# A change to a kernel

A Trainium2 kernel in Tile. Each change is traced through the code before it is run; then its result is given, and at the end why.

## The inputs

From the reference program:

~~~python
D_MODEL = 2048
BATCH = 1
SEQ = 256
DEPTH = 2
N_MIXERS = 2
N_MLSTM = (DEPTH + 1) // 2
N_GDN = DEPTH // 2
CHUNK = 64
EPS = 1e-6
ML_H = 4
ML_DV = D_MODEL // ML_H
ML_DQK = ML_DV // 2
GATE_SOFTCAP = 15.0
GK_H = 16
GV_H = 32
GD_K = 128
GD_V = 128
CONV_K = 4
MEM_LEN = 256
XA_H = 4
XA_DH = 128
D_FF = 4 * D_MODEL
ML_SPLITS = np.cumsum([ML_H * ML_DQK, ML_H * ML_DQK, ML_H * ML_DV, ML_H * ML_DV, ML_H]).tolist()
ML_IN = 2 * ML_H * ML_DQK + 2 * ML_H * ML_DV + 2 * ML_H
GDN_QKV = 2 * GK_H * GD_K + GV_H * GD_V
GDN_SPLITS = np.cumsum([GDN_QKV, GV_H * GD_V, GV_H]).tolist()
GDN_IN = GDN_QKV + GV_H * GD_V + 2 * GV_H
kernel_name = "hybrid_mlstm_gdn_memxattn_sandwich"
_drawn_inputs = setup_inputs
def setup_inputs(seed: int = 0) -> dict:
    key = jax.random.key(seed)
    ks = jax.random.split(key, 24)
    f32 = jnp.float32
    def nrm(k, shape, fan_in):
        return jax.random.normal(k, shape, f32) * (fan_in ** -0.5)
    def gain(k, shape):
        return 1.0 + 0.02 * jax.random.normal(k, shape, f32)
    dt = jnp.exp(jax.random.uniform(ks[20], (N_GDN, GV_H), f32) * (math.log(0.1) - math.log(0.001)) + math.log(0.001))
    return {
        "x": jax.random.normal(ks[0], (BATCH, SEQ, D_MODEL), f32),
        "mem": jax.random.normal(ks[1], (BATCH, MEM_LEN, D_MODEL), f32),
        "norm_g": gain(ks[2], (DEPTH, 6, D_MODEL)),
        "mem_norm_g": gain(ks[3], (D_MODEL,)),
        "w_mem_kv": nrm(ks[4], (D_MODEL, 2 * XA_H * XA_DH), D_MODEL),
        "w_xq": nrm(ks[5], (DEPTH, D_MODEL, XA_H * XA_DH), D_MODEL),
        "w_xo": nrm(ks[6], (DEPTH, XA_H * XA_DH, D_MODEL), XA_H * XA_DH),
        "w_up": nrm(ks[7], (DEPTH, D_MODEL, D_FF), D_MODEL),
        "w_down": nrm(ks[8], (DEPTH, D_FF, D_MODEL), D_FF),
        "mlstm_w_in": nrm(ks[9], (N_MLSTM, D_MODEL, ML_IN), D_MODEL),
        "mlstm_b_gates": jnp.concatenate([0.1 * jax.random.normal(ks[10], (N_MLSTM, ML_H), f32),
                                          3.0 + 3.0 * jax.random.uniform(ks[11], (N_MLSTM, ML_H), f32)], axis=-1),
        "mlstm_head_g": gain(ks[12], (N_MLSTM, ML_H * ML_DV)),
        "mlstm_w_out": nrm(ks[13], (N_MLSTM, ML_H * ML_DV, D_MODEL), ML_H * ML_DV),
        "gdn_w_in": nrm(ks[14], (N_GDN, D_MODEL, GDN_IN), D_MODEL),
        "gdn_conv_w": nrm(ks[15], (N_GDN, CONV_K, GDN_QKV), CONV_K),
        "gdn_a_log": jnp.log(jax.random.uniform(ks[16], (N_GDN, GV_H), f32, 1.0, 16.0)),
        "gdn_dt_bias": dt + jnp.log(-jnp.expm1(-dt)),
        "gdn_norm_g": gain(ks[17], (N_GDN, GD_V)),
        "gdn_w_out": nrm(ks[18], (N_GDN, GV_H * GD_V, D_MODEL), GV_H * GD_V),
    }
def setup_inputs(seed=0):
    import zlib
    import numpy as np
    out = dict(_drawn_inputs(seed))
    spreads = {}
    factors = {}
    for name, (base, spread) in spreads.items():
        noise = np.random.default_rng([zlib.crc32(name.encode()), seed]).standard_normal(out[name].shape)
        drawn = base * np.exp(spread * noise) if base else spread * noise
        out[name] = __import__('jax').numpy.asarray(drawn.astype(out[name].dtype))
    for name, factor in factors.items():
        out[name] = (out[name] * factor).astype(out[name].dtype)
    return out
~~~

## The kernel

This version passes the check below. Parts that the changes do not touch are left out, as marked.

~~~python
from contextlib import ExitStack
import concourse.bass as bass
from concourse import mybir
from concourse.masks import make_identity
from concourse._compat import with_exitstack
F32 = mybir.dt.float32
F32R = mybir.dt.float32r
AF = mybir.ActivationFunctionType
ALU = mybir.AluOpType
AX = mybir.AxisListType
PSUM = bass.MemoryType.PSUM
P = 128
T = 256
D = 2048
KB = D // P
UK = 4
UN = 512
EPS = 1e-6
ML_H, ML_DQK, ML_DV = 4, 256, 512
CAP = 15.0
GV_H, GK_H = 32, 16
GDN_QKV, GDN_Z = 8192, 4096
XA_H, XA_DH = 4, 128
D_FF = 8192
NQ = 8
FQ = D_FF // NQ
FK = FQ // P
FULL = (0, 2, 4)
URGENT = 200
COL_MEM, COL_HEAD, COL_GDN, COL_CONV = 192, 208, 224, 256
SOLVE_FROM = 6
class Weights:
    def __init__(self, tc, ctx, ahead, bufs):
        self.nc, self.tc = tc.nc, tc
        self.raw = ctx.enter_context(tc.tile_pool(name="wraw", bufs=bufs[0]))
        self.hi = ctx.enter_context(tc.tile_pool(name="whi", bufs=bufs[1]))
        self.lo = ctx.enter_context(tc.tile_pool(name="wlo", bufs=bufs[2]))
        self.plan, self.ready, self.ahead, self.done, self.taken = [], [], ahead, 0, 0
        self.first, self.splits, self.n_pair = 0, None, 0
    def add(self, key, w, k0, kn, n0, nn, tall=False):
        kk, un = (kn, P) if tall else (UK * P, UN)
        for n in range(n0, n0 + nn, un):
            w_n = min(un, n0 + nn - n)
            for k in range(k0, k0 + kn, kk):
                self.plan.append((key, w[k : min(k + kk, k0 + kn), n : n + w_n], None))
    def add_pair(self, key, w, k0, n0, parts):
        src = w[k0 : k0 + 2 * P, n0 : n0 + 2 * UN]
        self.plan += [(key, src, part) for part in parts]
    def begin_pair(self, key, src, part):
        nc, i = self.nc, self.done
        nf = 4 if part else 3
        if part == 0:
            self.n_pair += 1
            raw = self.rawp.tile([P, UK, UN], F32, tag=f"xs{self.n_pair % 2}", name=f"rawp{i}")
# ... lines 55 to 59 left out
        raw, sums = self.rows, self.sums
        hi, lo = [], []
        def split():
            ht = self.hi.tile([P, UK, UN], F32R, tag="hi", name=f"hi{i}")
            lt = self.lo.tile([P, UK, UN], F32R, tag="lo", name=f"lo{i}")
# ... lines 65 to 74 left out
            t = self.tsum.tile([P, UK, UN], F32, tag="tsum", name=f"tsum{i}")
# ... lines 76 to 86 left out
    def begin(self, place=None):
# ... lines 88 to 96 left out
        hi, lo, tiles, halves = [], [], [], []
        def take_tiles():
            if place:
                for j in range(kb):
                    for to, t in zip((hi, lo), place(j)):
                        to.append(t)
                return
            tiles.append(self.hi.tile([P, kb, un], F32R, tag="hi", name=f"hi{i}"))
            tiles.append(self.lo.tile([P, kb, un], F32R, tag="lo", name=f"lo{i}"))
            for to, t in zip((hi, lo), tiles):
                to += [t[:, j, :] for j in range(kb)]
        hb = kb // 2
        for k0 in range(0, kb, hb):
            raw = self.raw.tile([P, hb, un], F32, tag="raw", name=f"raw{i}_{k0}")
# ... lines 111 to 135 left out
    def prefetch(self, n):
        while self.done < min(len(self.plan), self.taken + n):
            for half in self.begin():
                with self.tc.high_priority(offset=self.first):
                    ins = half()
                if self.splits is not None and ins:
                    self.splits.append(ins[1])
    def take(self, key, ahead=None):
        self.prefetch(ahead or self.ahead)
        k, hi, lo, kb, n = self.ready[self.taken]
        assert k == key, (k, key)
        self.ready[self.taken] = None
        self.taken += 1
        return hi, lo, kb, n
@with_exitstack
def trunk(ctx: ExitStack, tc, x, mem, norm_g, mem_norm_g, w_mem_kv, w_xq, w_xo, w_up, w_down,
# ... lines 152 to 154 left out
    V, S, G, PE = nc.vector, nc.scalar, nc.gpsimd, nc.tensor
    const = ctx.enter_context(tc.tile_pool(name="const", bufs=1))
    ws = Weights(tc, ctx, ahead=3, bufs=(4, 3, 3))
    ws.rawp = const
    acts = ctx.enter_context(tc.tile_pool(name="acts", bufs=1))
    tmp = ctx.enter_context(tc.tile_pool(name="tmp", bufs=2))
    small = ctx.enter_context(tc.tile_pool(name="small", bufs=2))
    ps = ctx.enter_context(tc.tile_pool(name="ps", bufs=1, space=PSUM))
# ... lines 163 to 198 left out
    ident = const.tile([P, P], F32, name="ident")
    make_identity(nc, ident)
    ones = const.tile([P, P], F32, name="ones")
    G.memset(ones, 1.0)
    warm = const.tile([P, 1], F32, name="warm")
    eps_t = const.tile([P, 1], F32, name="eps_t")
    G.memset(eps_t, EPS)
    def mask(m, op, mult):
        G.memset(m, 1.0)
        G.affine_select(out=m, in_=m, compare_op=op, fill=0.0, base=0, pattern=[[mult, P]], channel_multiplier=-mult)
        return m
    masks, tri_gt = const.tile([P, 2, P], F32, name="masks"), const.tile([P, P], F32, name="tri_gt")
    tri_lt, tri_le = mask(masks[:, 0, :], ALU.is_gt, 1), mask(masks[:, 1, :], ALU.is_ge, 1)
    mask(tri_gt, ALU.is_gt, -1)
    def behind(ins, *others):
        for o in others:
            tc.add_manual_dep(ins.ins, o.ins.name, mybir.DependencyInfo(
                mybir.DependencyClass.NoSync, mybir.DependencyReason.DATA), reason="issue order")
    cols = const.tile([P, 512], F32, name="cols")
    rows = acts.tile([P, 4, P], F32, tag="h15", name="rows")
    mrows = small.tile([KB, P], F32, tag="mrows", bufs=1, name="mrows")
# ... lines 220 to 222 left out
    bg = const.tile([P, 8], F32, name="bg")
# ... lines 224 to 226 left out
    def gain(l, s, kb):
        c = (l * 6 + s) * 16 + kb
        return cols[:, c : c + 1]
    def psum(name):
        return ps.tile([P, 512], F32, tag="ps", bufs=3, name=name)
    def acc(name):
        return ps.tile([P, 512], F32, tag="acc", bufs=5, name=name)
    def t256(name, bufs=4):
        return tmp.tile([P, T], F32, tag="t256", bufs=bufs, name=name)
# ... lines 236 to 249 left out
    class Rms:
        def __init__(self, name, n=4):
            self.ss, self.name, self.n = small.tile([P, 2, n], F32, tag=f"ss{n}{name}", name="ss" + name), name, n
        def add(self, src, t, c):
            if self.n == 4:
                junk = tmp.tile([P, 512], F32, tag="pair", bufs=3, name="junk")
            else:
                junk = acts.tile([P, 1024], F32, tag="y0", name="junk")
            return S.activation(junk, src, AF.Square, accum_out=self.ss[:, t, c : c + 1])
        def sums(self):
            r = small.tile([P, 2], F32, tag="s" + self.name, name="s" + self.name)
            V.tensor_reduce(r, self.ss, AX.X, ALU.add)
            return r
        def rstd(self):
            r = self.sums()
            rsqrt(r, r, 1.0 / D, eps_t)
            return r
    def split_into(dst, src, scale=None):
        if scale is None:
            a = S.copy(dst[:, 0:T], src)
            return a, V.tensor_tensor(dst[:, T:], src, dst[:, 0:T], ALU.subtract)
        a = S.activation(dst[:, 0:T], src, AF.Copy, scale=scale)
        return a, V.scalar_tensor_tensor(dst[:, T:], src, scale, dst[:, 0:T], ALU.mult, ALU.subtract)
    def add_square(sums, src, first, eng):
        if first:
            S.activation(sums, src, AF.Square)
        else:
            sq = t256("sq")
            S.activation(sq, src, AF.Square)
            eng.tensor_tensor(sums, sums, sq, ALU.add)
    def token_sums(parts, name):
        p_ = psum(name)
        for i, s_ in enumerate(parts):
            for t in range(2):
                PE.matmul(p_[:, 2 * t : 2 * t + 2], s_[:, t * P : (t + 1) * P], ones[:, 0:2], start=(i == 0 and t == 0),
                          stop=(i == len(parts) - 1), skip_group_check=True)
        return p_[:, 0:4:2]
    def rsqrt(dst, src, scale, bias):
        S.activation(dst, src, AF.Sqrt, bias=bias, scale=scale)
        V.reciprocal(dst, dst)
    def spread(dst, col0, col1):
        for t, c in enumerate((col0, col1)):
            PE.matmul(dst[:, t * P : (t + 1) * P], c.to_broadcast([P, P]), ident, start=True, stop=True)
    class Bank:
        def __init__(self, t, wide):
            self.t, self.wide = t, wide
    def extra_unit(tag, t0):
        def place(j):
            if not isinstance(tag, str):
                return [tag.tile([P, 384], F32R, name=f"xw{i}{j}") for i in range(2)]
            return [acts.tile([P, UN], F32R, tag=f"{tag}{t0 + 4 * i + j}", name=f"xw{tag}{i}{j}") for i in range(2)]
        return ws.begin(place)
# ... lines 302 to 382 left out
    def prod_few(key, srcs):
        hi, _, nk, n = ws.take(key)
        a = acc(key)
        for k in range(nk):
            PE.matmul(a[: 2 * n], hi[k][:, : 2 * n], srcs[k][:, :], start=(k == 0), stop=(k == nk - 1))
        d = join(Bank(a, True), key, 2 * n)
        two = small.tile([2 * n, n], F32, tag="two" + key, bufs=1, name="two" + key)
        V.tensor_tensor(two, ident[: 2 * n, 0:n], ident[: 2 * n, n : 2 * n], ALU.add)
        p_ = psum(key + "p")
        for t in range(2):
            PE.matmul(p_[:, t * n : (t + 1) * n], d[: 2 * n, t * P : (t + 1) * P], two, start=True, stop=True)
        return p_[:, 0 : 2 * n].rearrange("p (t n) -> p t n", t=2)
    def prod_tok(key, srcs, n_ch, evac, after=None, post=None, start=None, free=None, split=False):
# ... lines 396 to 398 left out
        def fetch(i):
            c, k = steps[i]
            if k == 0:
                if start:
                    start(c)
                for t in range(2):
                    accs[c, t] = acc(f"{key}{c}_{t}")
            units[i] = ws.take(key, 2 if i == 0 and nk == UK else None)
        def run(i, t, j0=0, j1=UK):
            c, k = steps[i]
            hi, lo, kb, n = units[i]
            a = accs[c, t]
            for j in range(j0, j1):
                kk = k + j
                sh, sl = srcs[kk][:, t * P : (t + 1) * P], srcs[kk][:, T + t * P : T + (t + 1) * P]
                PE.matmul(a, sh, hi[j], start=(kk == 0), stop=False)
                PE.matmul(a, sh, lo[j], start=False, stop=False)
                end[0] = PE.matmul(a, sl, hi[j], start=False, stop=(kk == nk - 1))
        def done(i, t):
            c, k = steps[i]
            if k + UK == nk:
                evac(c, t, accs[c, t])
# ... lines 421 to 472 left out
    def new_x():
        return [const.tile([P, D], F32, tag=f"xs{t}", name=f"xs{t}") for t in range(2)]
    xt, x_d = new_x(), tc.dram_tile([2, P, D], F32, name="x_d")
    class Chunk:
        def __init__(self, c):
            self.c = c
        def __getitem__(self, at):
            p, t, s_ = at
            lo = s_.start or 0
            hi = UN if s_.stop is None else s_.stop
            return xt[t][p, self.c * UN + lo : self.c * UN + hi]
    xk = [Chunk(c) for c in range(4)]
    def park():
        for t in range(2):
            nc.gpsimd.dma_start(x_d[t], xt[t])
    def unpark():
        xt[:] = new_x()
        for t in range(2):
            nc.gpsimd.dma_start(xt[t], x_d[t])
    def new_h(n=KB):
        return [acts.tile([P, 2 * T], F32R, tag=f"h{k}", name=f"h{k}") for k in range(n)]
    def new_u(n=KB):
        return [acts.tile([P, 2 * T], F32R, tag=f"u{k}", name=f"u{k}") for k in range(n)]
    def spread_sb(r, name):
        p_ = psum(name)
        spread(p_, r[:, 0:1], r[:, 1:2])
        b = acts.tile([P, T], F32, tag="rb", bufs=2, name="rb")
        S.copy(b, p_[:, 0:T])
        return b
    class Scales:
        def __init__(self, rstd, name):
            self.rstd, self.name, self.made = rstd, name, None
        def _make(self):
            if self.made is None:
                r = self.rstd()
                self.made = (r, spread_sb(r, self.name + "_rb"))
            return self.made
        tok = property(lambda self: self._make()[0])
        row = property(lambda self: self._make()[1])
    class Post:
        def __init__(self, l, s, nxt, bias=None, warm=False, early=False):
            self.l, self.s, self.nxt, self.bias, self.g, self.r = l, s, nxt, bias, {}, {}
            self.warm, self.added, self.last_a, self.last_v, self.first = warm, None, None, None, None
            self.y = [acts.tile([P, 2, 512], F32, tag=f"y{c}", name=f"y{c}") for c in range(4)]
            self.rms, self.pre, self.h = Rms("post"), {}, [None] * KB
            self.early, self.more, self.y3 = early, None, {}
            for ch in range(4 if early else 2):
                self.load_gain(ch)
        def load_gain(self, ch):
            if self.early:
                self.g[ch] = acts.tile([P, 512], F32, tag=f"u{12 + ch}", name=f"g{ch}")
            else:
                self.g[ch] = tmp.tile([P, 512], F32, tag="gain", name=f"g{ch}")
            src = norm_g[self.l : self.l + 1, self.s, ch * 512 : (ch + 1) * 512]
            (nc.gpsimd if self.early else nc.sync).dma_start(self.g[ch], src.to_broadcast([P, 512]))
        def add(self, ch, t, a, first):
            d = self.y[ch][:, t, :]
            return S.copy(d, a) if first else V.tensor_tensor(d, a, d, ALU.add)
        def take(self, ch, t, a, plus=False):
            d = self.y[ch][:, t, :]
# ... lines 533 to 538 left out
            if ch == 2:
                p_ = self.pre[t] = small.tile([P, 1], F32, tag=f"pre{t}", name="pre")
# ... lines 541 to 543 left out
            if ch == 3:
                r = self.r[t] = small.tile([P, 1], F32, tag=f"rpost{t}", name="rpost")
# ... lines 546 to 549 left out
                if not self.nxt:
                    self.y3[t] = tmp.tile([P, 512], F32, tag="pair", bufs=3, name="y3")
                    V.tensor_tensor(self.y3[t], a, self.g[ch], ALU.mult)
                    self.invert()
                    return
                self.late = lambda: V.tensor_tensor(d, a, self.g[ch], ALU.mult)
                if self.nxt and t == 0:
                    self.residual(0, 0)
                    self.first = self.residual(1, 0)
                    self.late()
                return
            self.later(V.tensor_tensor(d, a, self.g[ch], ALU.mult))
            if t == 1 and ch < 2 and not self.early:
                self.load_gain(ch + 2)
        def later(self, ins):
            if self.first:
                behind(ins, self.first)
        def residual(self, ch, t):
            x_, y_ = xk[ch][:, t, :], self.y3[t] if ch == 3 and self.y3 else self.y[ch][:, t, :]
            return V.scalar_tensor_tensor(x_, y_, self.r[t], x_, ALU.mult, ALU.add)
        def act(self, ins):
            if self.last_a and ins is not self.last_a:
                behind(ins, self.last_a)
            self.last_a = ins
        def vec(self, ins):
            if self.last_v and ins is not self.last_v:
                behind(ins, self.last_v)
            self.last_v = ins
        def half(self, ch, t):
            banks = [psum(f"lth{ch}") for _ in range(2)]
            for i in (0, 2, 1, 3):
                PE.transpose(banks[i // 2][:, i % 2 * P : (i % 2 + 1) * P], xk[ch][:, t, i * P : (i + 1) * P], ident)
            for i in (0, 2, 1, 3):
                kb = ch * 4 + i
                if t == 0:
                    self.h[kb] = acts.tile([P, 2 * T], F32R, tag=f"h{kb}", name=f"h{kb}")
                g_, d, s_ = gain(*self.nxt, kb), self.h[kb], banks[i // 2][:, i % 2 * P : (i % 2 + 1) * P]
                self.act(S.activation(d[:, t * P : (t + 1) * P], s_, AF.Copy, scale=g_))
                self.vec(V.scalar_tensor_tensor(d[:, T + t * P : T + (t + 1) * P], s_, g_, d[:, t * P : (t + 1) * P],
                                                ALU.mult, ALU.subtract))
        def both(self, ch):
            self.h[ch * 4 : ch * 4 + 4] = [acts.tile([P, 2 * T], F32R, tag=f"h{kb}", name=f"h{kb}")
                                           for kb in range(ch * 4, ch * 4 + 4)]
            for a, v in feed(xk[ch], ch, self.h, lambda k: gain(*self.nxt, k), every=True):
                self.act(a)
                self.vec(v)
        def square(self, half, t):
            self.act(self.x_rms.add(xt[t][:, half * 1024 : (half + 1) * 1024], t, half))
        def split(self, half):
            self.order(*half(self.order))
        def order(self, a, v):
            self.act(a)
            self.vec(v)
        def ahead(self):
            self.half(0, 0)
        def advance(self):
            if self.added:
                self.vec(self.added)
            self.half(1, 0)
            self.x_rms = Rms("x", 2)
            return self
        def between(self, i):
# ... lines 612 to 622 left out
            elif i == 2:
                self.vec(self.late())
                self.both(2)
                for t in range(2):
# ... lines 627 to 644 left out
    kv = kv_stack.enter_context(tc.tile_pool(name="kv", bufs=1))
    kmT = kv.tile([P, XA_H, T], F32, name="kmT")
    vm = kv.tile([P, 2, 512], F32, name="vm")
    mtok = [acts.tile([P, 2, 512], F32, tag=f"y{c}", name=f"mtok{c}") for c in range(4)]
    mrms, xrms = Rms("mem"), Rms("x")
    def load(dst, src, c):
        return nc.sync.dma_start(dst[c], src[0, :, c * 512 : (c + 1) * 512].rearrange("(t p) d -> p t d", p=P))
    def squares(rms, tok, c, after):
        for t in range(2):
            behind(rms.add(tok[c][:, t, :], t, c), after)
    first = []
    for c in range(4):
# ... lines 657 to 665 left out
    small_d(bg, mlstm_b_gates[0:1].to_broadcast([P, 8]))
    def warm_up(n, other=None):
        for _ in range(n):
            m = PE.matmul(idle[:, 0:P], ident, ones, start=True, stop=True)
            if other:
                behind(m, other)
        return m
    idle = acc("idle")
    warmed = warm_up(8)
    cps = psum("cps")
    behind(PE.transpose(cps[:, 0:KB], mrows, ident[:KB, :KB]), warmed)
    V.tensor_copy(cols[:, COL_MEM : COL_MEM + KB], cps[:, 0:KB])
    def columns(i0, i1):
        cps = psum("cps")
        for i in range(i0, i1):
            PE.transpose(cps[:, i * P : (i + 1) * P], rows[:, i, :], ident)
        V.tensor_copy(cols[:, i0 * P : i1 * P], cps[:, i0 * P : i1 * P])
    mh, h0 = new_u(), new_h(15)
    last = []
    def chain(a, v):
        if last:
            behind(a, last[0])
            behind(v, last[1])
        last[:] = a, v
    def load_x(c):
        behind(V.memset(xk[c][:1, 0, 0:1], 0.0), splits[2 * c + 5])
        for t in range(2):
            nc.sync.dma_start(xk[c][:, t, :], x[0, t * P : (t + 1) * P, c * 512 : (c + 1) * 512])
    def mem_chunk(c, other=None):
        banks = [psum(f"mtp{c}") for _ in range(2)]
        for i in range(4):
            for t in range(2):
                m = PE.transpose(banks[i % 2][:, i // 2 * T + t * P : i // 2 * T + (t + 1) * P],
                                 mtok[c][:, t, i * P : (i + 1) * P], ident)
                if other:
                    behind(m, other)
        for i in range(4):
            k = c * 4 + i
            chain(*split_into(mh[k], banks[i % 2][:, i // 2 * T : (i // 2 + 1) * T], cols[:, COL_MEM + k : COL_MEM + k + 1]))
            if i % 2:
                chain(*first.pop(0)())
                splits.append(last[1])
        return m
    def next_chunk(u, other):
        if u == 3:
            return None
        if u:
            squares(mrms, mtok, u - 1, last[0])
        if u < 2:
            first.extend(ws.begin())
        return mem_chunk(u + 1, other)
    splits = []
    ws.splits = splits
# ... lines 719 to 724 left out
    h0 += [acts.tile([P, 2 * T], F32R, tag="h15", name="h15")]
    def x_chunk(c):
        a = feed(xk[c], c, h0, lambda k: gain(0, 0, k))[0]
        if c < 2:
            load_x(c + 2)
            squares(mrms, mtok, c + 2, a)
        else:
            squares(xrms, xk, c - 2, a)
    rm = []
    def ev_vm(c, t, a):
        if t == 0:
            rm.append(mrms.rstd())
        S.activation(vm[:, t, :], a, AF.Copy, scale=rm[0][:, t : t + 1])
    prod_tok("v_m", mh, 1, ev_vm, after=x_chunk)
# ... lines 739 to 745 left out
    def x_rest(c):
        if todo:
            k, t = todo.pop(0)
            xrms.add(xk[k][:, t, :], t, k)
    def mlstm(sc, h, rms, before):
        rs = Scales(rms.rstd, "ml")
        qk = [acts.tile([P, 2, T], F32, tag=f"u{f}", name=f"qk{f}") for f in range(8)]
        def ev_q(f, a):
            d = join(a, "q")
            V.scalar_tensor_tensor(qk[f][:, 0, :], d, ML_DQK ** -0.5, rs.row, ALU.mult, ALU.mult)
        def ev_k(f, a):
            d = join(a, "k")
            V.tensor_tensor(qk[f][:, 1, :], d, rs.row, ALU.mult)
        prod_feat("q", h, 8, ev_q, before=before)
        prod_feat("k", h, 8, ev_k)
        gz = small.tile([P, 2, 8], F32, tag="gz", name="gz")
# ... lines 762 to 764 left out
        th = small.tile([P, 2, 8], F32, tag="gz2", name="th")
        S.activation(th, gz, AF.Tanh, scale=1.0 / CAP)
        ig, e, u, um, lf = (small.tile([P, 2, 4], F32, tag=f"mg{i}", name=f"mg{i}") for i in range(5))
# ... lines 768 to 776 left out
        for hd in range(ML_H):
            l0 = sc.tile([P, T], F32, tag="l0", name="l0")
            l1 = sc.tile([P, P], F32, tag="l1", name="l1")
# ... lines 780 to 787 left out
            dm = sc.tile([P, 3, P], F32, tag="dm", name="dm")
# ... lines 789 to 798 left out
            pm_ = sc.tile([P, 3, P], F32, tag="pm", bufs=4, name="pm")
            V.tensor_tensor(pm_, sp[:, 0:384].rearrange("p (b t) -> p b t", b=3), dm, ALU.mult)
            pm.append(pm_)
        dp = psum("dp")
        for hd in range(ML_H):
# ... lines 804 to 807 left out
        rd = sc.tile([P, 8], F32, tag="rd", bufs=1, name="rd")
        nd = sc.tile([P, 8], F32, tag="nd", bufs=1, name="nd")
# ... lines 810 to 814 left out
        num = [acts.tile([P, 4, T], F32, tag=f"y{k}", name=f"num{k}") for k in range(4)]
        def head_out(hd):
            hs = sc.tile([P, T], F32, tag="hs", name="hs")
            v = vs[hd]
            for f in range(4):
# ... lines 820 to 823 left out
                PE.matmul(np_[:, P:T], v[:, 1, c : c + P], pm[hd][:, 1, :], start=False, stop=True,
                          skip_group_check=True)
                S.copy(num[hd][:, f, :], np_[:, 0:T])
                add_square(hs, num[hd][:, f, :], f == 0, V)
            cb = sc.tile([P, 2], F32, tag="cb", name="cb")
# ... lines 829 to 839 left out
        def ev_v(c, t, a):
            if t == 0:
                vs[c] = sc.tile([P, 2, 512], F32, tag="v", name="v")
            S.activation(vs[c][:, t, :], a, AF.Copy, scale=rs.tok[:, t : t + 1])
            if t == 1:
                head_out(c)
        prod_tok("v", h, 4, ev_v)
        y = new_u()
        def ev_o(f, a):
            d = join(a, "o")
            V.tensor_tensor(d, d, rs.row, ALU.mult)
            S.activation(d, d, AF.Sigmoid)
            V.tensor_tensor(d, d, num[f // 4][:, f % 4, :], ALU.mult)
            split_into(y[f], d)
        prod_feat("o", h, KB, ev_o)
        return y, Post(0, 1, (0, 2))
    def out_proj(key, y, post, free, plus=False, more=None):
        post.more = more
        prod_tok(key, y, 4, lambda ch, t, a: post.take(ch, t, a, plus), post=post, free=free)
        return post.advance()
    def cross(sc, l, lead):
        h, rms = lead.h, lead.x_rms
        rs = small.tile([P, 2], F32, tag="rs", name="rs")
        kmT = sc.tile([P, XA_H, T], F32, bufs=1, name="kmT")
        nc.gpsimd.dma_start(kmT.rearrange("p h m -> p (h m)"), km_d)
        vm = sc.tile([P, 2, 512], F32, bufs=1, name="vm")
        nc.gpsimd.dma_start(vm.rearrange("p m d -> p (m d)"), vm_d)
        prs, sums, soft, then = [], [], [], {}
        def scales(c):
            if c == 3:
                rt = rms.rstd()
                V.tensor_scalar(rs, rt, XA_DH ** -0.5, None, ALU.mult)
                S.activation(warm, rt[:, 0:1], AF.Exp)
        def ev_q(f, b):
            qT = sc.tile([P, T], F32, tag="xq", name="xq")
# ... lines 875 to 879 left out
            mx = small.tile([P, 2], F32, tag="mx", name="mx")
            V.tensor_reduce(mx, sp.rearrange("p (t m) -> p t m", t=2), AX.X, ALU.max)
            V.scalar_tensor_tensor(mx, mx, -1.0, rs, ALU.mult, ALU.mult)
            pr = sc.tile([P, 2, T], F32, tag="pr", bufs=4, name="pr")
            sm = small.tile([P, 2], F32, tag="sm", name="sm")
            for t in range(2):
                a = S.activation(pr[:, t, :], sp[:, t * T : (t + 1) * T], AF.Exp, bias=mx[:, t : t + 1],
                                 scale=rs[:, t : t + 1], accum_out=sm[:, t : t + 1])
            sums.append(sm)
            V.reciprocal(sm, sm)
            for t in range(2):
                v = V.tensor_scalar(pr[:, t, :], pr[:, t, :], sm[:, t : t + 1], None, ALU.mult)
            prs.append(pr)
            soft.append((a, v))
        prod_feat("xq", h, XA_H - 1, ev_q, before=scales, lead=lead)
        o = new_u(XA_H)
        def attend(f):
            tp = psum("xt")
            for m in range(2):
                for t in range(2):
                    PE.transpose(tp[:, m * T + t * P : m * T + (t + 1) * P], prs[f][:, t, m * P : (m + 1) * P], ident)
            prT = sc.tile([P, 2, T], F32, tag="prT", name="prT")
            S.copy(prT, tp.rearrange("p (m t) -> p m t", m=2))
            op = psum("xop")
            for m in range(2):
                PE.matmul(op[:, 0:T], vm[:, m, f * P : (f + 1) * P], prT[:, m, :], start=(m == 0), stop=(m == 1))
            return split_into(o[f], op[:, 0:T])
        done = [attend(f) for f in range(XA_H - 1)]
        prod_tall("xq", h, 1, lambda f, a: ev_q(XA_H - 1, a), ahead=1, then=then)
        for halves, others in ((lead.units[1][1:], soft[0]), (ws.begin(), done[1])):
            for half in halves:
                for ins, other in zip(half(), others):
                    behind(ins, other)
        attend(XA_H - 1)
        S.sqrt(warm, sums[-1][:, 0:1])
        return out_proj("xo", o, Post(l, 3, (l, 4), warm=True, early=True), (("h", 8), ("u", 4)))
    def mlp_bias(rms):
        s2 = small.tile([P, 2], F32, tag="s2", name="s2")
        V.tensor_scalar(s2, rms.sums(), 1.0 / D, EPS, ALU.mult, ALU.add)
        V.scalar_tensor_tensor(s2, s2, EPS, s2, ALU.mult, ALU.mult)
        return s2
    class Half:
        made = 0
        def __init__(self, mp, par, combine):
            self.mp, self.combine, self.forms = mp, combine, []
            self.u = [acts.tile([P, 2 * T], F32R, tag=f"u{par * FK + k}", name=f"u{par * FK + k}") for k in range(FK)]
        def evac(self, f, b):
            if f % 4 == 0:
                self.full = self.mp.tile([P, 4, T], F32, tag="u32", bufs=2, name="u32")
            full, h_ = self.full[:, f % 4, :], t256("h_up")
            with tc.high_priority(offset=URGENT):
                S.copy(full, b.t[:, 0:T])
                S.copy(h_, b.t[:, T:])
            nc.gpsimd.dma_start(full, h_, accum_op=ALU.add)
            S.activation(full, full, AF.Relu)
            S.activation(full, full, AF.Square)
            split_into(self.u[f], full)
            if self.combine and f % 4 == 3:
                self.combos(f // 4)
        def combos(self, half):
            a = self.full.rearrange("p (j i) (t x) -> p j i t x", j=2, t=2)
            (a11, a21), (a12, a22) = ([a[:, :, i, t, :] for t in range(2)] for i in range(2))
            s_ = self.mp.tile([P, 4, 2, P], F32, tag="ssum", name="ssum")
            i = self.made % 3
            h_, l_ = (acts.tile([P, 4, 2, P], F32R, tag=f"y{2 + n}", name=f"s{n}") if i == 2 else
                      self.mp.tile([P, 4, 2, P], F32R, tag=f"s{n}{i}", name=f"s{n}") for n in range(2))
            Half.made += 1
            V.tensor_tensor(s_[:, 0], a21, a22, ALU.add)
            V.tensor_tensor(s_[:, 2], a11, a21, ALU.subtract)
            V.tensor_tensor(s_[:, 1], s_[:, 0], a11, ALU.subtract)
            V.tensor_tensor(s_[:, 3], a12, s_[:, 1], ALU.subtract)
            S.copy(h_, s_)
            V.tensor_tensor(l_, s_, h_, ALU.subtract)
            self.forms.append((h_, l_))
        def form(self, i, j):
            h_, l_ = self.forms[j // 2]
            return h_[:, i, j % 2, :], l_[:, i, j % 2, :]
        def block(self, k, t):
            u = self.u[k]
            return u[:, t * P : (t + 1) * P], u[:, T + t * P : T + (t + 1) * P]
    def mlp(l, lead):
        mp_stack = ExitStack()
        mp = ws.tsum = mp_stack.enter_context(tc.tile_pool(name="mp", bufs=1))
        h = lead.h
        cur = Half(mp, 0, True)
        def first_evac(f, b):
            cur.evac(f, b)
            if f == 3:
                for t in range(2):
                    S.copy(xt[t][:1, 0:1], xt[t][:1, 0:1])
                park()
        prod_feat("up", h, FK, first_evac, lead=lead)
        Half.made = 0
        sums_d = tc.dram_tile([15, P, 512], F32, name="sums_d")
        post, kept = None, None
        def store(i, n, st, first):
            nc.gpsimd.dma_start(sums_d[i : i + n].rearrange("a p n -> p a n"), st, **({} if first else dict(accum_op=ALU.add)))
        def keep(i, tiles, first, tag=None):
            n = len(tiles)
            if tag:
                st = acts.tile([P, 2, 512], F32, tag=tag, name="kept")
            else:
                st = tmp.tile([P, 1, 512], F32, tag="pair", bufs=3, name="kept")
            for q, b in enumerate(tiles):
                S.copy(st[:, q, :], b)
            store(i, n, st, first)
        def keep_group(g, banks, part, first):
            if kept:
                for i in ((0, 1, 2), (3, 4, 5, 6))[part]:
                    V.tensor_tensor(kept[i], banks[i], kept[i], ALU.add)
            elif part == 0:
                keep(7 * g, banks[:2], first, "y0")
                keep(7 * g + 2, banks[2:3], first)
            else:
                keep(7 * g + 3, banks[3:5], first, "y1")
                keep(7 * g + 5, banks[5:6], first)
                keep(7 * g + 6, banks[6:7], first)
        def fetch(g):
            c11, c21, c12, m5 = (post.y[2 * g + ch][:, t, :] for ch in range(2) for t in range(2))
            m1, m6, m7 = (tmp.tile([P, 512], F32, tag="pair", bufs=3, name=f"m{i}") for i in range(3))
            k_ = [m1, c11, c12, m5, m6, m7, c21]
            for i, d in enumerate(k_):
                nc.gpsimd.dma_start(d, sums_d[7 * g + i])
            return k_
        def combine(k_):
            m1, c11, c12, m5, m6, m7, c21 = k_
            for d, a, b, op in ((m6, m6, m1, ALU.add), (m7, m7, m6, ALU.add), (c11, c11, m1, ALU.add),
                                (c12, c12, m6, ALU.add), (c12, c12, m5, ALU.add), (m5, m5, m7, ALU.add),
                                (c21, m7, c21, ALU.subtract)):
                V.tensor_tensor(d, a, b, op)
        def keep_plain(ch, t, a, first):
            st = tmp.tile([P, 1, 512], F32, tag="pair", bufs=3, name="kept")
            if (ch, t) == (0, 1):
                S.activation(st[:, 0, :], a, AF.Copy, scale=-1.0)
            else:
                S.copy(st[:, 0, :], a)
            i = {(0, 0): 8, (1, 0): 9, (0, 1): 13, (1, 1): 14}[ch, t]
            store(i, 1, st, first and i == 14)
        for c in range(NQ - 1):
            nxt = Half(mp, (c + 1) % 2, c < NQ - 2)
            full, end = c in FULL, c == NQ - 2
            if end:
                post = Post(l, 5, (1, 0) if l == 0 else None)
                combine(fetch(1))
                d = post.y[3][:, 1, :]
                m = tmp.tile([P, 512], F32, tag="pair", bufs=3, name="m")
# ... lines 1026 to 1028 left out
            for f in range(FK):
# ... lines 1030 to 1035 left out
                nxt.evac(f, Bank(a, True))
                g, j, parts = (f // 4, f % 4, (0, 1)) if full else (0, f // 2, (f % 2,))
                if j == 0 and parts[0] == 0:
                    banks = [acc(f"m{i}") for i in range(5)] + [psum(f"m{i}") for i in range(5, 7)]
# ... lines 1040 to 1054 left out
            if end:
                combine(kept)
            if end:
                unpark()
            if not full:
                first = c == min(i for i in range(NQ) if i not in FULL)
# ... lines 1061 to 1068 left out
        def last(ch, t, a):
            post.take(ch, t, a, True)
            if ch == 3:
                for i in range(4):
                    post.residual(i, t)
                    (nc.sync if i % 2 else nc.scalar).dma_start(out[0, t * P : (t + 1) * P, i * 512 : (i + 1) * 512],
                                                                xk[i][:, t, :])
        prod_tok("down", u, 4, last, split=True)
    def softplus(z, n):
        a, e, u, m, r = (acts.tile([P, 2, n], F32, tag=f"u{8 + i}", name="sp_" + nm) for i, nm in enumerate("aeumr"))
        V.tensor_scalar(a, z, -1.0, None, ALU.mult)
        V.tensor_tensor(a, a, z, ALU.max)
        S.activation(e, a, AF.Exp, scale=-1.0)
# ... lines 1082 to 1091 left out
    def gdn(g0, lead):
# ... lines 1093 to 1102 left out
        nrk = g0.tile([P, 2, GK_H], F32, name="nrk")
        bq = g0.tile([P, 2, GK_H], F32, name="bq")
        def conv(ch, a, dst):
            pad = gp.tile([P, 3 + T], F32, tag="pad", bufs=4, name="pad")
            G.memset(pad[:, 0:3], 0.0)
            d = join(a, "cv")
            padded.append(V.tensor_tensor(pad[:, 3:], d, rs.row, ALU.mult))
            w = [cols[:, COL_CONV + j * 64 + ch : COL_CONV + j * 64 + ch + 1] for j in range(4)]
            c = t256("cv")
            S.activation(c, pad[:, 3:], AF.Copy, scale=w[3])
            for j in range(3):
                V.scalar_tensor_tensor(c, pad[:, j : j + T], w[j], c, ALU.mult, ALU.add)
            S.activation(dst, c, AF.Silu)
        vts, padded, steps = {}, [], {3: 12, 4: 8, 5: 6, 6: 6}
        def prod_v(c):
            vts[c] = [acts.tile([P, 2, T], F32, tag=f"u{c % 2 * 2 + i}", name=f"vT{c}_{i}") for i in range(2)]
            return prod_tall("gv", h, 4, lambda f, a: conv(32 + c * 4 + f, a, vts[c][f // 2][:, f % 2, :]),
                             wide=c not in steps)
        def store_v(c):
            for t in range(2):
                vp = psum("vp")
                for f in range(4):
                    PE.transpose(vp[:, f * P : (f + 1) * P], vts[c][f // 2][:, f % 2, t * P : (t + 1) * P], ident)
                o_ = acts.tile([P, 512], F32, tag=f"u{14 + t}", name=f"v4_{c}_{t}")
                S.copy(o_, vp)
                nc.gpsimd.dma_start(v_d[c, :, t, :], o_)
        gp_stack = ExitStack()
        gp = gp_stack.enter_context(tc.tile_pool(name="gp", bufs=1))
        with tc.tile_pool(name="gd1", bufs=1) as sc:
            dtb = sc.tile([P, 32], F32, name="dtb")
            nc.scalar.dma_start(dtb, gdn_dt_bias[0:1].to_broadcast([P, 32]))
            na = sc.tile([P, 32], F32, name="na")
            nc.scalar.dma_start(na, gdn_a_log[0:1].to_broadcast([P, 32]))
            z = sc.tile([P, 2, 64], F32, name="ab_z")
            def gates():
# ... lines 1138 to 1142 left out
                lnb = sc.tile([P, 2, 32], F32, name="lnb")
                V.tensor_scalar(lnb, z[:, :, 0:32], -1.0, None, ALU.mult)
                g = sc.tile([P, 2, 32], F32, name="g")
# ... lines 1146 to 1152 left out
                cumr = acts.tile([32, 2 * P], F32, tag="u13", name="cumr")
                V.tensor_copy(cumr, p_[0:32, P : 3 * P])
                nc.gpsimd.dma_start(g_d, cumr)
                sufb = sc.tile([P, 32], F32, name="sufb")
                V.tensor_tensor(sufb, p_[:, 0:32], lnb[:, 0, :], ALU.add)
                cum = sc.tile([P, 2, 32], F32, name="cum")
                V.tensor_copy(cum, p_[:, 32:96].rearrange("p (t h) -> p t h", t=2))
                cml = sc.tile([P, 2, 32], F32, name="cml")
# ... lines 1161 to 1163 left out
            def load_rows(grp):
                rows_of[grp] = []
                for tt in range(2):
                    r_ = acts.tile([P, 4, P], F32, tag=f"u{8 + grp % 2 * 2 + tt}", name="grow")
                    src = g_d[grp * 4 : grp * 4 + 4, tt * P : (tt + 1) * P]
                    nc.gpsimd.dma_start(r_, src.unsqueeze(0).to_broadcast([P, 4, P]))
                    rows_of[grp].append(r_)
            def decays(grp):
                dm = [acts.tile([P, 2, 3, P], F32, tag=f"y{grp % 2 * 2 + i}", name="gdm") for i in range(2)]
# ... lines 1173 to 1186 left out
            def prod_q(c):
                def ev(f, a):
                    if f == 0:
                        qks[c] = [acts.tile([P, 2, T], F32, tag=f"u{(c % 2) * 4 + i}", name=f"gqk{c * 4 + i}")
                                  for i in range(4)]
                    conv(c * 4 + f, a, qks[c][f][:, 1, :])
                if c:
                    prod_tall("gq", h, 4, ev, wide=True)
                else:
                    prod_feat("gq", h, 4, ev, lead=lead)
                    behind(S.activation(na, na, AF.Exp), lead.last_a)
            def prod_k(c):
                prod_tall("gk", h, 4, lambda f, a: conv(16 + c * 4 + f, a, qks[c][f][:, 0, :]), wide=True)
            def norms(c):
                sp = psum("l2")
                for i in range(4):
                    sq = acts.tile([P, 2, T], F32, tag=f"u{12 + i % 2}", name="l2sq")
                    S.activation(sq, qks[c][i], AF.Square)
                    for a_ in range(2):
                        for t in range(2):
# ... lines 1207 to 1209 left out
                rk = sc.tile([P, 2, 4], F32, tag="rk", bufs=2, name="rk")
# ... lines 1211 to 1214 left out
            def pairs(grp):
                dm = decays(grp)
                at = g0.tile([P, 6, 4, P], F32, tag="at", name="at")
                for kh in range(2):
                    i = grp % 2 * 2 + kh
                    t_, rk = qks[grp // 2][i], rks[grp // 2]
                    gm = sc.tile([P, 2, 3, P], F32, tag="gm", bufs=2, name="gm")
# ... lines 1222 to 1241 left out
            def early_z(c):
                def ev(ch, t, a):
                    o_ = acts.tile([P, 512], F32, tag=f"u{14 + t}", name="zst")
                    S.activation(o_, a, AF.Silu, scale=rs.tok[:, t : t + 1])
                    nc.gpsimd.dma_start(z_d[c, :, t, :], o_)
                prod_tok("gz", h, 1, ev)
# ... lines 1248 to 1263 left out
            rkt = sc.tile([32, P], F32, name="rkt")
# ... lines 1265 to 1267 left out
        with tc.tile_pool(name="gd2", bufs=1) as sc:
            def solve():
                rki = sc.tile([P, 2, 1, 32], F32, name="rki")
                nc.gpsimd.dma_start(rki, rk_d.rearrange("r v (c i) -> (r v c) i", c=2))
                tm = sc.tile([P, 2, 32, 32], F32, name="tm")
                tn = [acts.tile([P, 32, 32], F32, tag=f"y{2 + i}", name="tnt") for i in range(2)]
                clear = G.memset(tm, 0.0)
                G.memset(tm.rearrange("p s c i -> p s (c i)")[:, :, 0:1024:33], 1.0)
                work = g0.tile([P, 2560], F32, tag="at", name="solve_w")
                am = work[:, 0:2048].rearrange("p (s j i) -> p s j i", s=2, j=32)
                pv = work[:, 2048:].rearrange("p (s c) -> p s c", s=2)
                d_ = nc.gpsimd.dma_start(work[:, 0:2048], a_d.rearrange("p s j i -> p (s j i)"))
                behind(clear, d_)
                after = yield
                behind(V.tensor_tensor(am, am, rki.to_broadcast([P, 2, 32, 32]), ALU.mult), after)
                for s in range(31):
                    n, w = 31 - s, s + 1
                    p_ = pv[:, :, 0 : w * n].rearrange("p s (c i) -> p s c i", i=n)
                    m = V.tensor_tensor(p_, tm[:, :, 0:w, s : s + 1].to_broadcast([P, 2, w, n]),
                                        am[:, :, s : s + 1, s + 1 :].to_broadcast([P, 2, w, n]), ALU.mult)
                    behind(m, after)
                    V.tensor_tensor(tm[:, :, 0:w, s + 1 :], tm[:, :, 0:w, s + 1 :], p_, ALU.subtract)
                    after = yield
# ... lines 1291 to 1306 left out
        with tc.tile_pool(name="gd3", bufs=1) as sc:
            tfs = [sc.tile([P, 2, 4, P], F32, name=f"tf{i}") for i in range(2)]
            tns = [sc.tile([P, 2, 4, 64], F32, name=f"tn{i}") for i in range(2)]
# ... lines 1310 to 1312 left out
            ab = g0.tile([P, 6, 4, P], F32, tag="at", name="ab")
            half = [slice(c2 * 64, c2 * 64 + 64) for c2 in range(2)]
            vs, zss = {}, {}
            def load(grp):
                vs[grp] = sc.tile([P, 2, 512], F32, tag="vt", bufs=2, name="vt")
# ... lines 1318 to 1328 left out
            def load_ab(grp, i):
                if grp < GV_H // 4:
                    nc.gpsimd.dma_start(ab[:, i * 3 : i * 3 + 3], at_d[grp][:, i * 3 : i * 3 + 3])
            def load_z(grp):
                if 4 <= grp < GV_H // 4:
                    zss[grp] = sc.tile([P, 2, 512], F32, tag="zs", name="zs")
                    nc.gpsimd.dma_start(zss[grp], z_d[grp - 4])
            def together(m, first):
                if first:
                    behind(m, first)
                return first or m
            def core(grp, zs, ys):
# ... lines 1341 to 1372 left out
                for c2 in range(2):
                    S.copy(tf[q1[c2], :, :, q2[c2]], x4(q1[c2]))
                np_ = psum("np")
                xp = psum("xp")
# ... lines 1377 to 1381 left out
                na_ = tmp.tile([P, 512], F32, tag="pair", bufs=3, name="na")
# ... lines 1383 to 1385 left out
                for tt in range(2):
                    for hh in range(4):
                        c = (tt * 4 + hh) * 64
                        PE.matmul(xp[half[0], c : c + 64], na_[half[1], c : c + 64], tf[half[1], tt, hh, half[1]],
                                  start=(tt == 0 and hh == 0), stop=(tt == 1 and hh == 3), skip_group_check=True)
                S.copy(tf[half[0], :, :, half[1]], xp[half[0]].rearrange("p (t h i) -> p t h i", t=2, h=4))
                for tt in range(2):
                    if tt == 1:
# ... lines 1394 to 1404 left out
                    for hh in range(4):
                        PE.matmul(wp[:, hh * P : (hh + 1) * P], tf[:, tt, hh, :], vt[:, tt, hh * P : (hh + 1) * P],
                                  start=(hh == 0), stop=(hh == 3), skip_group_check=True)
                    S.copy(w[:, tt, :], wp)
                ops = []
                ss = sc.tile([P, 2, 4], F32, tag="ss", bufs=2, name="ss")
                for tt in range(2):
# ... lines 1412 to 1417 left out
                    sq = tmp.tile([P, 4, P], F32, tag="pair", bufs=3, name="osq")
                    S.activation(sq, op.rearrange("p (h e) -> p h e", h=4), AF.Square)
                    V.tensor_reduce(ss[:, tt, :], sq, AX.X, ALU.add)
                    ops.append(op)
                load_ab(grp + 1, 1)
                for tt in range(2):
# ... lines 1424 to 1438 left out
                for i in (3, 2, 1, 0):
                    split_into(ys[i], tps[i % 2][:, i // 2 * T : (i // 2 + 1) * T], cols[:, COL_GDN : COL_GDN + 1])
                load_z(grp + 1)
            def gate(g4):
                zs = acts.tile([P, 2, 512], F32, tag=f"y{g4 % 2}", name="zs")
                prod_tok("gz", h, 1, lambda ch, t, a: S.activation(zs[:, t, :], a, AF.Silu, scale=rs.tok[:, t : t + 1]))
                return zs
# ... lines 1446 to 1455 left out
            def later(ch):
                core(4 + ch, zss.pop(4 + ch), y2[ch * 4 : ch * 4 + 4])
# ... lines 1458 to 1460 left out
    for l in range(2):
        if l == 0:
            with tc.tile_pool(name="ml", bufs=2) as sc:
                y, post = mlstm(sc, h0, xrms, x_rest)
        else:
            ws.first = 400
            with tc.tile_pool(name="g0", bufs=1) as g0:
                y, post = gdn(g0, lead)
            ws.first = 0
        with tc.tile_pool(name="wx", bufs=1) as wx:
            key, free = (("g_out", (("u", 8), ("u", 0))), ("m_out", (("h", 8), ("u", 0))))[l == 0]
            lead = out_proj(key, y, post, free, l == 1, wx)
            with tc.tile_pool(name="xa", bufs=2) as sc:
                lead = cross(sc, l, lead)
        lead = mlp(l, lead)
_INS = ["x", "mem", "norm_g", "mem_norm_g", "w_mem_kv", "w_xq", "w_xo", "w_up", "w_down", "mlstm_w_in",
        "mlstm_b_gates", "mlstm_head_g", "mlstm_w_out", "gdn_w_in", "gdn_conv_w", "gdn_a_log", "gdn_dt_bias",
        "gdn_norm_g", "gdn_w_out"]
def kernel(**inputs):
# ... lines 1480 to 1485 left out
    for name in _INS:
        a = np.ascontiguousarray(inputs[name])
        arrays[f"in_{name}"] = a
        args.append(nc.dram_tensor(f"in_{name}", a.shape, mybir.dt.from_np(a.dtype), kind="ExternalInput").ap())
    args.append(nc.dram_tensor("out_x", inputs["x"].shape, F32, kind="ExternalOutput").ap())
# ... lines 1491 to 1495 left out
~~~

## The check

Each version is built for the chip and then run in the instruction-level simulator with its race detector on. The run must end, and the outputs must be finite and agree with the reference within bounds. A version can fail by a data race, a semaphore race, a deadlock, NaN or inf, wrong values, a read of memory that it has not written, or a refusal by the build. The simulator fills memory that was never written with NaN and refuses most reads of bytes that still belong to an earlier tile. Tile gives a tile its slot at its first write; tiles of one tag take their slots in the order in which the code first writes them, while other ready work may be reordered; a deadlock over slots is found when the kernel is built.

## Change 1, to the kernel above

~~~diff
--- before.py
+++ after.py
@@ -919,7 +919,7 @@
         V.scalar_tensor_tensor(s2, s2, EPS, s2, ALU.mult, ALU.mult)
         return s2
     class Half:
-        made = 0
+        made, late = 0, []
         def __init__(self, mp, par, combine):
             self.mp, self.combine, self.forms = mp, combine, []
             self.u = [acts.tile([P, 2 * T], F32R, tag=f"u{par * FK + k}", name=f"u{par * FK + k}") for k in range(FK)]
@@ -929,15 +929,24 @@
             full, h_ = self.full[:, f % 4, :], t256("h_up")
             with tc.high_priority(offset=URGENT):
                 S.copy(full, b.t[:, 0:T])
-                S.copy(h_, b.t[:, T:])
+                a = S.copy(h_, b.t[:, T:])
             nc.gpsimd.dma_start(full, h_, accum_op=ALU.add)
-            S.activation(full, full, AF.Relu)
-            S.activation(full, full, AF.Square)
-            split_into(self.u[f], full)
-            if self.combine and f % 4 == 3:
-                self.combos(f // 4)
-        def combos(self, half):
-            a = self.full.rearrange("p (j i) (t x) -> p j i t x", j=2, t=2)
+            Half.flush(a)
+            Half.late.append((self, f, self.full))
+        @classmethod
+        def flush(cls, other=None):
+            for half, f, all_ in cls.late:
+                full = all_[:, f % 4, :]
+                a = S.activation(full, full, AF.Relu)
+                if other:
+                    behind(a, other)
+                S.activation(full, full, AF.Square)
+                split_into(half.u[f], full)
+                if half.combine and f % 4 == 3:
+                    half.combos(f // 4, all_)
+            cls.late = []
+        def combos(self, half, all_):
+            a = all_.rearrange("p (j i) (t x) -> p j i t x", j=2, t=2)
             (a11, a21), (a12, a22) = ([a[:, :, i, t, :] for t in range(2)] for i in range(2))
             s_ = self.mp.tile([P, 4, 2, P], F32, tag="ssum", name="ssum")
             i = self.made % 3
@@ -1057,6 +1066,7 @@
             if end:
                 unpark()
             if not full:
+                Half.flush()
                 first = c == min(i for i in range(NQ) if i not in FULL)
                 prod_tok("down", cur.u, 2, lambda ch, t, a: post.add(ch + 2, t, a, False) if end else
                          keep_plain(ch, t, a, first))
~~~

### Trace

1. Hunks in order.
 - `made, late = 0, []`: a class list of pending work.
 - `evac`: the second bank copy is named `a`. The Relu, Square, `split_into` and `combos` of feature f leave this call. `Half.flush(a)` runs older entries, then `(self, f, self.full)` is queued.
 - `flush`: repeats the removed operations on `all_[:, f % 4, :]`, with a NoSync edge from Relu to `a`, and calls `combos(f // 4, all_)`. Touches `u32`, the `u` tags, `ssum`, `s0i`/`s1i` and `y2`/`y3`.
 - `combos` reads `all_` instead of `self.full`.
 - `mlp`: `Half.flush()` under `if not full`, before `prod_tok("down", cur.u, ...)`.

2. Are the new names and operands sound? `late` is a class attribute; `cls.late = []` inside a classmethod rebinds it on `Half`, and `Half.late.append` uses the same attribute. `behind(a, other)` is given two instruction objects, both on ScalarE, as elsewhere in the file. The edge points from a later Relu to an earlier copy, so that edge alone makes no cycle. The arithmetic and its operands are unchanged. `combos` does not use its argument `half`. Nothing here is illegal for an engine.

3. Does delaying by one feature overrun `u32` (`bufs=2`)? Trip f=4 of a half: `self.full` becomes a second tile and its first write is `S.copy(full, b.t[:, 0:T])`. The entry for f=3 still holds the first tile. That makes two tiles for two slots. The flush in the same call then reads the first tile, after which it is free. At f=0 of the next half the third tile needs the first tile's slot, whose readers (f=0..3 and `combos(0)`) were all emitted by evac(4). Keeping `all_` in the entry means that f=3 does not read the new tile. Closed by `Half.late.append((self, f, self.full))`.

4. Is `cur.u[7]` written before it is read? After the first `prod_feat("up", ...)` the entry (half 0, 7) is pending. In loop c=0, `nxt.evac(0, Bank(a, True))` comes before the product code for f=0 and flushes it, so `u[7]` and `forms[1]` exist in program order before `j // 2 == 1` is asked for at f=2. For c=1, 3, 5 and 6 the new flush empties the list after f=7. For c=2 and c=4, full passes, f=7 of `nxt` stays pending until evac(0) of c+1. At c=6 the flush comes before the final `prod_tok("down", u, ...)`. No entry is left over for the second layer. Presence in program order holds; which slots those tiles take is a separate matter.

5. Which slots do the `forms` take, now that `combos` runs later? The chooser is `i = self.made % 3`, with `Half.made += 1`, and `mlp` contains `Half.made = 0` directly after the first `prod_feat`. Before the change, layer 0 ran: half 0, f=3: made 0, i=0 (tags `s00`, `s10`); f=7: made 1, i=1 (`s01`, `s11`); then the reset. The two forms of half 0 had different slots.
 After the change: the f=3 entry is flushed by evac(4), inside `prod_feat`: made 0, i=0, `s00`/`s10`, made becomes 1. The f=7 entry is still queued when `Half.made = 0` runs. At c=0, `nxt.evac(0)` flushes it: made is 0, so i=0 again. `forms[1]` of half 0 asks for `s00`/`s10`, the tags of `forms[0]` of the same half. The pool is `tc.tile_pool(name="mp", bufs=1)`, and no `bufs` is given on these tiles: one slot per tag.

6. Is `forms[0]` dead before `forms[1]` must be written? c=0 is in `FULL`, so `g, j, parts = (f // 4, f % 4, (0, 1))`. The product lines themselves are partly left out (1040 to 1054), but `form(i, j)` picks `self.forms[j // 2]`, and the printed indexing runs j=0..3 twice:
 - f=0,1: g=0, `forms[0]`.
 - f=2,3: g=0, `forms[1]`.
 - f=4,5: g=1, `forms[0]` again.
 - f=6,7: g=1, `forms[1]`.
 Seven sums are kept per g (`keep(7 * g, ...)`, `sums_d` with 15 slices), so group 1 needs the whole contraction again, with `forms[0]` in it. The first write of `forms[1]`, `S.copy(h_, s_)`, therefore needs the `s00` slot, and that slot is released only after the matmuls of f=4 and f=5.

7. Could the scheduler run the f=4,5 matmuls early and so free the slot? At j == 0 of g=1, `banks = [acc(f"m{i}") for i in range(5)] + [psum(f"m{i}") for i in range(5, 7)]`. Tag `acc` has `bufs=5`, and group 0 holds all five. Tag `ps` has `bufs=3`, two of them held by group 0, with the third passing the `up` banks through. All eight PSUM banks are accounted for. Group 1's first write into an `acc` bank must wait for group 0's bank to be released, which follows its `keep_group` copies, which follow the end of its accumulation at f=3. For the banks that a form feeds, `m2` to `m4` of the five, that accumulation includes the f=2,3 products reading `forms[1]`.

8. The ring is then closed: `forms[1]` write waits for release of `forms[0]`; that waits for the group 1 products at j=0,1; those wait for group 0's five `acc` banks; those wait for the group 0 products at j=2,3; those wait for the `forms[1]` write. Reordering of ready work does not help, since no member is ready. Moving ScalarE work around does not help either: the wait is on slots, not on a queue position.

9. Comparison with the legitimate reuse: before the change, `nxt` at c=0, f=3 also asked for `s00` while half 0's `forms[0]` was live. That write waited only for f=5 of group 1, and `nxt`'s forms are first read at c=1, so no product of c=0 depended on it. The chain had an end; the new one feeds a product that precedes the release.

10. Remaining places. `ssum`, one slot: its readers are the two operations directly after it, but at c=0 it stays held by the stuck `S.copy(h_, s_)`, a consequence and not a second cause. `t256("h_up")`: the DMA that reads `h_` is issued as before. The DMA accumulate into `full` precedes Relu by the tracked dependence on the same tile, and Tile emits that wait. Feature 3's park step in `first_evac` touches only `xt` and `x_d`.

11. Weighing: the ordering of reads after writes is sound, and no value would be altered if the program could be scheduled. The certain fault is the shift of half 0's second `combos` past `Half.made = 0`, which gives two simultaneously needed forms one slot. It arises in layer 0, first pass, on every schedule. The forecast is a slot deadlock found while the kernel is built.

Verdict before the run: it deadlocks (chance of passing: 4 in 100).

### Result

The version deadlocked.

~~~text
DeadlockException: Deadlock detected!
Tile g2_10816 (needed by I-10817, InstDMACopy from kernel.py::527) is waiting for a slot of tag 'gain' of pool 'tmp' (bufs=2); all of that tag's slots are held by g0_9961, g1_9963.
Tile s0_5264 (needed by I-5270, InstTensorCopy from kernel.py::960) is waiting for a slot of tag 's00' of pool 'mp' (bufs=1); all of that tag's slots are held by s0_5174.
Tile rawp109_5787 (needed by I-5788, InstDMACopy from kernel.py::56) is waiting for a slot of tag 'xs1' of pool 'const' (bufs=1); all of that tag's slots are held by rawp103_5578.
Tile tsum103_5583 (needed by I-5584, InstTensorTensor from kernel.py::67) is waiting for a slot of tag 'tsum' of pool 'mp' (bufs=1); all of that tag's slots are held by tsum100_5485.
Tile raw108_0_5768 (needed by I-5769, InstDMACopy from kernel.py::111) is waiting for a slot of tag 'raw' of pool 'wraw' (bufs=4); all of that tag's slots are held by raw102_0_5552, raw102_8_5554, raw105_0_5677, raw105_8_5679.
Tile hi101_5505 (needed by I-5507, InstTensorCopy from kernel.py::71) is waiting for a slot of tag 'hi' of pool 'whi' (bufs=3); all of that tag's slots are held by hi100_5483, hi97_5392, hi98_5414.
Tile ssum_5661 (needed by I-5665, InstTensorTensor from kernel.py::957) is waiting for a slot of tag 'ssum' (without tag= or offset=, a tile's tag is its name) of pool 'mp' (bufs=1); all of that tag's slots are held by ssum_5263.
Tile rawp112_5878 (needed by I-5879, InstDMACopy from kernel.py::56) is waiting for a slot of tag 'xs0' of pool 'const' (bufs=1); all of that tag's slots are held by rawp106_5696.
If the tiles on a line above must be live at the same time, raise bufs= for their tag or give some of them another tag.
  line 1501, in kernel: with tile.TileContext(nc) as tc:
~~~

## Trying a fix

Trace step 5 found it, and step 8 closes the ring: s0_5264 waits for 's00' of pool 'mp' (bufs=1), held by s0_5174. The patch lets the queued f=7 entry reach `combos` before `Half.made = 0`; flushing there restores the original slot rotation and keeps every other delay.

~~~diff
--- before.py
+++ after.py
@@ -979,4 +979,5 @@
                 park()
         prod_feat("up", h, FK, first_evac, lead=lead)
+        Half.flush()
         Half.made = 0
         sums_d = tc.dram_tile([15, P, 512], F32, name="sums_d")
~~~

Half 0 now takes `s00` and `s01` again, so group 0 can finish before group 1 needs its banks. Later halves take the same indices as in the passing kernel. Left over is the f=7 entry of each full pass, flushed one trip later; its slot's earlier readers are all products already traced. A second ring through `u32`, `ssum` or `y2` behind the left-out lines is possible but unlikely, since no printed order forms one. Chance of passing: 86 in 100.

The patched version passed the check.

The pass confirms that keeping the reset clear of queued work suffices; it does not confirm the PSUM leg of step 8, on which the try leans and which rests on left-out lines. The patch cures the fault, but gives up the delay of f=7 in half 0 and its edge behind a later copy. Taking the index when `evac` queues the entry would be another place, untested; the patched version was not run on a chip.

## Why change 1 failed

The deciding rule is in the code: `bufs=1`, with no `bufs=` on the tile, gives one slot per tag, so two tiles that are needed together need different tags or a larger `bufs=` for their tag. `combos` takes its tag from a shared counter when it runs, not when its feature is queued. Before the change, `evac` called `combos` directly, so both calls for half 0 came before the reset.

On a chip. The build stops while the instructions are being ordered, so no program exists and nothing reaches a chip.

The trace in hindsight. Steps 5 and 6 decided the forecast, and they hold. Step 10 counts too few readers of `ssum`: the operations that fill `s_[:, 1]` and `s_[:, 3]` also read the tile, which does not change its conclusion. Step 10's remark on `ssum` is borne out: `ssum_5661` waits for `ssum_5263`, the tile numbered just before `s0_5264`.

Steps 6 and 7 rested in part on left-out product lines and, for the third `ps` bank, on a guess. The message lists no waiting `acc` or `ps` tile, so the PSUM leg of step 8 stays unconfirmed even after the patched version passed. `hi101_5505` waiting for `hi` slots is another leg that could hold group 1 back. The message does not contradict step 3: `u32` is not among the starved tags.

To carry over. When a change defers calls that pick a slot from a shared counter, place every reset of that counter against the new time of the calls, and recount which tags the simultaneously live tiles receive.
